# A change to a kernel

A Trainium2 kernel in Tile for eight cores. Each change is traced through the code before it is run; then its result is given, and at the end why.

## The inputs

From the reference program:

~~~python
D_MODEL = 2048
BATCH = 1
SEQ = 256
DEPTH = 1
GRID_W = 64
HEAD_DIM = 128
N_HEADS = D_MODEL // HEAD_DIM
N_HEADS_NA = N_HEADS // 4
N_HEADS_DIL = N_HEADS - N_HEADS_NA
W_NA = N_HEADS_NA * HEAD_DIM
W_DIL = N_HEADS_DIL * HEAD_DIM
NA_ROWS = 8
NA_COLS = 16
NA_QCOLS = 16
NA_KCOLS = NA_QCOLS + NA_COLS
DIL_PAIRS = ((128, 1), (512, 4), (2048, 16))
D_FF = 5632
PLE_DIM = 256
ROPE_THETA = 10000.0
EPS = 1e-6
NEG = -1e30
kernel_name = "hymba_style_na_dilated_macaron_encoder"
_drawn_inputs = setup_float32
def setup_float32(seed: int = 0) -> dict:
    key = jax.random.key(0)
    ks = jax.random.split(key, 24)
    D = D_MODEL
    f32 = jnp.float32
    def nrm(k, shape, scale):
        return jax.random.normal(k, shape, f32) * scale
    def gain(k):
        return 1.0 + 0.05 * jax.random.normal(k, (DEPTH, D), f32)
    return {
        "x": nrm(ks[0], (BATCH, SEQ, D), 1.0),
        "p": nrm(ks[1], (DEPTH, BATCH, SEQ, PLE_DIM), 1.0),
        "ffn1_pre_g": gain(ks[2]),
        "ffn1_w_gate": nrm(ks[3], (DEPTH, D, D_FF), D ** -0.5),
        "ffn1_w_up": nrm(ks[4], (DEPTH, D, D_FF), D ** -0.5),
        "ffn1_w_down": nrm(ks[5], (DEPTH, D_FF, D), D_FF ** -0.5),
        "ffn1_post_g": gain(ks[6]),
        "mix_pre_g": gain(ks[7]),
        "w_qkv": nrm(ks[8], (DEPTH, D, 3 * D), D ** -0.5),
        "na_rpb": nrm(ks[9], (DEPTH, N_HEADS_NA, 2 * NA_ROWS - 1, 2 * NA_COLS - 1), 0.1),
        "out_g": gain(ks[10]),
        "w_o": nrm(ks[11], (DEPTH, D, D), D ** -0.5),
        "mix_post_g": gain(ks[12]),
        "ffn2_pre_g": gain(ks[13]),
        "ffn2_w_gate": nrm(ks[14], (DEPTH, D, D_FF), D ** -0.5),
        "ffn2_w_up": nrm(ks[15], (DEPTH, D, D_FF), D ** -0.5),
        "ffn2_w_down": nrm(ks[16], (DEPTH, D_FF, D), D_FF ** -0.5),
        "ffn2_post_g": gain(ks[17]),
        "ple_pre_g": gain(ks[18]),
        "w_ple_gate": nrm(ks[19], (DEPTH, D, D), D ** -0.5),
        "w_ple_proj": nrm(ks[20], (DEPTH, PLE_DIM, D), PLE_DIM ** -0.5),
        "ple_post_g": gain(ks[21]),
    }
def setup_float32(seed=0):
    import zlib
    import numpy as np
    out = dict(_drawn_inputs(seed))
    spreads = {}
    factors = {'ffn2_pre_g': 2.84, 'ffn2_post_g': 4.12, 'ple_pre_g': 18.896, 'ple_post_g': 3.03}
    for name, (base, spread) in spreads.items():
        noise = np.random.default_rng([zlib.crc32(name.encode()), seed]).standard_normal(out[name].shape)
        drawn = base * np.exp(spread * noise) if base else spread * noise
        out[name] = __import__('jax').numpy.asarray(drawn.astype(out[name].dtype))
    for name, factor in factors.items():
        out[name] = (out[name] * factor).astype(out[name].dtype)
    return out
def setup_inputs():
    return {k: jnp.asarray(v).astype(jnp.bfloat16) for k, v in setup_float32(0).items()}
~~~

## The kernel

This version passes the check below. Parts that the changes do not touch are left out, as marked.

~~~python
import ml_dtypes
import numpy as np
import concourse.bass as bass
from concourse import mybir
BF = mybir.dt.bfloat16
F32 = mybir.dt.float32
U16 = mybir.dt.uint16
ACT = mybir.ActivationFunctionType
ALU = mybir.AluOpType
GR = [list(range(8))]
AX = ("core_a", "core_b", "hbm")
D, FF, SEQ, HD = 2048, 704, 256, 128
EPS = 1e-6
def input_shard_spec():
    col3, row3 = (None, None, AX), (None, AX, None)
    return {
        "ffn1_w_gate": col3,
        "ffn1_w_up": col3,
        "ffn1_w_down": row3,
        "ffn2_w_gate": col3,
        "ffn2_w_up": col3,
        "ffn2_w_down": row3,
# ... lines 23 to 32 left out
    mult = (np.abs(diff) <= 64).astype(np.float64)
# ... lines 34 to 46 left out
    hl = np.zeros((2, 128, 2, 2, 256), ml_dtypes.bfloat16)
# ... lines 48 to 53 left out
def _bf_tables():
# ... lines 55 to 57 left out
    out[:, 256:272] = np.tile(np.eye(16), (8, 1))
# ... lines 59 to 63 left out
def kernel(tc, ins, outs):
# ... lines 65 to 67 left out
    rot, hl = _tables()
    tabs = nc.inline_tensor(rot, name="tabs_rot")
    hltabs = nc.inline_tensor(hl, name="tabs_bias")
    btabs = nc.inline_tensor(bft, name="tabs_bf16")
    ftabs = nc.inline_tensor(flt, name="tabs_flip")
    E = mybir.EngineType
# ... lines 74 to 78 left out
    ):
        def ps(shape=(128, 512), dt=F32, tag="A"):
            return psum.tile(list(shape), dt, tag=tag, name="ps" + tag, bufs=6 if tag == "A" else 2)
        def sb(shape, dt, name, tag=None):
            return pool.tile(shape, dt, name=name, tag=tag or name)
        def wk(shape, dt, tag, bufs=2):
            return work.tile(list(shape), dt, tag=tag, name=tag, bufs=bufs)
        def load(dst, src, gate=None):
            d = nc.sync.dma_start(out=dst, in_=src)
            if gate is not None:
                tc.add_manual_dep(
                    d.ins,
                    gate.ins.name,
                    mybir.DependencyInfo(mybir.DependencyClass.Sync, mybir.DependencyReason.DATA),
                    reason="keep the DMA queues free for the exchange",
                )
            return d
        bt = sb([128, 272], BF, "bt")
        ident, ones, sel = bt[:, 0:128], bt[:, 128:256], bt[:, 256:272]
# ... lines 98 to 105 left out
        h1 = sb([128, 6, 256], BF, "h1")
# ... lines 107 to 116 left out
        gall = sb([98, 128], BF, "gall")
        def load_x(hf, c0, c1):
            load(xs[:, hf, c0:c1], ins["x"][0][128 * hf : 128 * hf + 128, c0:c1])
        load_x(0, 0, 512)
# ... lines 121 to 123 left out
        def gu_src(i):
            return (
                ins[f"ffn{i + 1}_w_gate"][0].rearrange("(k p) f -> p k f", p=128),
                ins[f"ffn{i + 1}_w_up"][0].rearrange("(k p) f -> p k f", p=128),
            )
        wg, wu = gu_src(0)
        def load_gu1(k0, k1):
            load(wgu[0][:, k0:k1, 0:704], wg[:, k0:k1, :])
            load(wgu[0][:, k0:k1, 768:1408], wu[:, k0:k1, 0:640])
        def load_mix(k0, k1):
            load(wgu[0][:, k0:k1, 704:768], wu[:, k0:k1, 640:704])
        gnames = ("ffn1_post_g", "mix_pre_g", "mix_post_g", "ffn2_pre_g", "ffn2_post_g", "ple_pre_g")
# ... lines 136 to 146 left out
        voff = nc.sync.snap(var * 128, min_val=0, max_val=128)
        xo = sb([32, D], BF, "xo", "S4")
        def load_gain(i):
            load(gall[16 * i : 16 * i + 16, :], ins[gnames[i]][0].rearrange("(a p) -> a p", p=128))
# ... lines 151 to 169 left out
        wq = [sb([128, 16, 256], BF, f"wq{i}") for i in range(3)]
        def load_wq(i, base, gate=None, ks=(0, 8), n=8):
            off = nc.sync.snap(pid * 256 + var * (1024 * (i + 1)) + base, min_val=0, max_val=6144 - 256)
            for a in ks:
                load(
                    wq[i][:, a : a + n],
                    ins["w_qkv"][0].rearrange("(k p) f -> p k f", p=128)[:, a : a + n, bass.ds(off, 256)],
                    gate,
                )
        load_wq(1, 512, None, (0,))
        tb = sb([128, 2, 256], F32, "tb")
        hl = sb([128, 2, 2, 256], BF, "hl")
# ... lines 182 to 196 left out
        rx = sb([128, 2], F32, "rx")
        rb = sb([128, 2, 128], F32, "rb")
        ssx = sb([128, 2, 2], F32, "ssx")
        jks = sb([128, 2, 2048], BF, "jks", "S2")
        warm(7)
        def gain():
            gp = ps((128, 16), BF, "B")
            nc.tensor.transpose(gp[:], g0[:], bt[0:16, 0:16])
            nc.vector.tensor_copy(g0T[:], gp[:])
        def x_sq(hf, c):
            cs = slice(512, 2048) if c else slice(0, 512)
            nc.scalar.activation(jks[:, hf, cs], xs[:, hf, cs], ACT.Square, accum_out=ssx[:, hf, c : c + 1])
        def x_in(hf, d4, step=2, hook=lambda: None):
            tk = slice(128 * hf, 128 * hf + 128)
            tp = ps((128, 4, 128), BF, "B")
            for i in range(4):
                dt = d4 * 4 + i
                nc.tensor.transpose(tp[:, i, :], xs[:, hf, 128 * dt : 128 * dt + 128], ident)
            hook()
            for i in range(0, 4, step):
                dt = d4 * 4 + i
                nc.vector.tensor_tensor(
                    u0[:, dt : dt + step, tk], tp[:, i : i + step], g0T[:, dt : dt + step].unsqueeze(2).to_broadcast([128, step, 128]), ALU.mult
                )
        def x_rstd():
            sx, lnx = wk([128, 2], F32, "ssb"), wk([128, 2], F32, "lnx")
            nc.vector.tensor_tensor(sx[:], ssx[:, :, 0], ssx[:, :, 1], ALU.add)
            nc.scalar.activation(lnx[:], sx[:], ACT.Ln, bias=eps[:], scale=1.0 / D)
            nc.scalar.activation(rx[:], lnx[:], ACT.Exp, scale=-0.5)
        def x_bc():
            hi, lo = wk([128, 2, 128], BF, "sil", 4), wk([128, 2, 128], BF, "sil", 4)
            p = ps((128, 2, 128), F32, "B")
            for hf in range(2):
                nc.vector.tensor_scalar(hi[:, hf, :], ident, rx[:, hf : hf + 1], None, ALU.mult)
                nc.vector.scalar_tensor_tensor(lo[:, hf, :], ident, rx[:, hf : hf + 1], hi[:, hf, :], ALU.mult, ALU.subtract)
            nc.tensor.matmul(p[:], lhsT=ones, rhs=hi[:], start=True, stop=False)
            nc.tensor.matmul(p[:], lhsT=ones, rhs=lo[:], start=False, stop=True)
            nc.vector.tensor_copy(rb[:], p[:])
        for c in range(2):
            for hf in range(2):
                x_sq(hf, c)
        rsr = [[sb([128, D], BF, f"rsr{hf}") for hf in range(2)]] * 3
        uag = [[sb([128, 2, 8, 128], BF, f"uag{hf}") for hf in range(2)]] * 3
        yag = [sb([128, 2, 8, 130], BF, f"yag{hf}") for hf in range(2)]
        sag = {k: sb([128, 2], BF, f"sag{k[0]}{k[1]}") for k in ((0, 0), (0, 1), (1, 0), (2, 0), (2, 1))}
        utc = [[None, None] for i in range(3)]
        shared = [t[:] for row in [rsr[0], uag[0], yag, list(sag.values())] for t in row]
        with tc.collective(replica_groups=GR, shared_outs=shared, sems=30) as cc:
            sems = list(cc.sems)
            parts = [None, None]
            held = {}
            def send(dst, src, raw=False, pair=None, **kw):
                first = held.pop(pair, None)
                r = first[0] if first else sems.pop()
                if raw:
                    inc = cc.remote_dma_broadcast_einops(dst.bitcast(U16), src.bitcast(U16), remote_sem=r, **kw)
                else:
                    inc = cc.remote_dma_broadcast_einops(dst, src, remote_sem=r, **kw)
                if pair is not None and not first:
                    held[pair] = (r, inc, dst)
                elif first:
                    cc.wait_inc(r, first[1] + inc, acquire=[first[2], dst])
                else:
                    cc.wait_inc(r, inc, acquire=[dst])
            def gu_lhs(i, j, m, k):
                c = 640 if j == 5 else 768 * m + 128 * j
                return wgu[i][:, k, c : c + 128]
            def evac(c, dst, src, r=None):
                if c % 2:
                    return nc.scalar.activation(dst, src, ACT.Copy, scale=1.0 if r is None else r)
                if r is not None:
                    return nc.vector.tensor_scalar(dst, src, r, None, ALU.mult)
                return nc.vector.tensor_copy(dst, src)
            pd = {}
            def down_c(i, hf, hh, c, hook=None, at=0, tags="AAAA"):
                if c == 0 and hf == 0:
                    parts[0] = sb([128, 2, D], BF, f"part{i}", "S3" if i else "S2")
                tk = slice(128 * hf, 128 * hf + 128)
                if c < 2:
                    pd[c] = ps(tag=tags[c])
                for j in range(5):
                    nc.tensor.matmul(
                        pd[c][:], lhsT=hh[:, j, tk], rhs=wdn[i][:, j, 512 * c : 512 * c + 512], start=c < 2 and j == 0,
                        stop=c > 1 and j == 4, skip_group_check=True,
                    )
                    if hook is not None and j == at:
                        hook()
                if c == 0:
                    return None
                if c == 1:
                    for a in range(2):
                        for b in range(2):
                            if a:
                                pd[2 + b] = ps(tag=tags[2 + b])
                            rows = slice(64 * b, 64 * b + 64)
                            nc.tensor.matmul(
                                pd[2 * a + b][:], lhsT=hh[rows, 5, tk], rhs=wdt[rows, a], start=a == 1, stop=a == 0, skip_group_check=True
                            )
                cut = 1 if i == 0 and hf else 2
                for e in (0, 1) if c == 1 else (c,):
                    z = evac(e, parts[0][:, hf, 512 * e : 512 * e + 512], pd[e][:], rx[:, hf : hf + 1] if i == 0 else sag[1, 0][:].bitcast(F32) if hf == 0 else None)
                if i and hf:
                    if c:
                        a2a(i, hf, 512 * c if c > 1 else 0, 512 * c + 512)
                elif c == cut:
                    a2a(i, hf, 0, 512 * cut + 512)
                elif c == 3:
                    a2a(i, hf, 512 * cut + 512, 2048)
                return z
            def a2a(i, hf, c0, c1):
                cs = slice(c0, c1)
                send(rsr[i][hf][:, cs], parts[0][:, hf, cs], rearrange="R (S t) d -> S (R t) d")
            def ag(i, hf, n, src):
                send(uag[i][hf][:, n], src.rearrange("p a b -> p (a b)"), pair=(i, hf) if (i, hf) in ((1, 1), (2, 0)) else None, repeat="R p f -> S p R f")
            def bc_tok(g):
                return g.unsqueeze(2).to_broadcast([128, 16, 16])
            def bc_dt(r):
                return r.unsqueeze(1).to_broadcast([128, 16, 16])
            def rstd(p):
                ln, r = wk([128, 16], F32, "ln"), wk([128, 16], F32, "rstd")
                nc.scalar.activation(ln[:], p, ACT.Ln, bias=eps[:], scale=1.0 / D)
                nc.scalar.activation(r[:], ln[:], ACT.Exp, scale=-0.5)
                return r
            def rstd_dve(p, fill=lambda: None, rows=128, cols=16):
                x, t, r = (wk([128, 16], F32, n)[0:rows, 0:cols] for n in ("ln", "nt", "rstd"))
                I32 = mybir.dt.int32
                nc.vector.tensor_scalar(x, p, 1.0 / D, EPS, ALU.mult, ALU.add)
                nc.vector.tensor_scalar(t.bitcast(I32), x.bitcast(I32), 1, None, ALU.logical_shift_right)
                fill()
                nc.vector.tensor_scalar(r.bitcast(I32), t.bitcast(I32), -1.0, float(0x5F3759DF), ALU.mult, ALU.add)
                for _ in range(2):
                    fill()
                    nc.vector.tensor_tensor(t, r, r, ALU.mult)
                    fill()
                    nc.vector.scalar_tensor_tensor(t, t, -0.5, x, ALU.mult, ALU.mult)
                    fill()
                    nc.vector.scalar_tensor_tensor(r, t, 1.5, r, ALU.add, ALU.mult)
                return r
            def bcast_d(r):
                hi, lo = wk([128, 128], BF, "sil", 4), wk([128, 128], BF, "sil", 4)
                nc.vector.tensor_scalar(hi[:], ident, r, None, ALU.mult)
                nc.vector.scalar_tensor_tensor(lo[:], ident, r, hi[:], ALU.mult, ALU.subtract)
                return hi, lo
            def bcast_p(hl_):
                p = ps((128, 128), F32, "B")
                nc.tensor.matmul(p[:], lhsT=ones, rhs=hl_[0][:], start=True, stop=False)
                nc.tensor.matmul(p[:], lhsT=ones, rhs=hl_[1][:], start=False, stop=True)
                return p
            def rope_k(hf, p):
                tk = slice(128 * hf, 128 * hf + 128)
                nc.vector.tensor_tensor(tb[:, :, tk], tb[:, :, tk], p[:].unsqueeze(1).to_broadcast([128, 2, 128]), ALU.mult)
            def rope_q(hf):
                tk = slice(128 * hf, 128 * hf + 128)
                nc.vector.tensor_scalar(tq[:, :, tk], tb[:, :, tk], -(HD**-0.5), None, ALU.mult)
            class Boundary:
                def __init__(s, i, hf):
                    s.i, s.hf = i, hf
                    s.late = (i, hf) in sag
                    s.hidden = (i, hf) in ((1, 1), (2, 0))
                    s.quick = (i, hf) in ((0, 1), (1, 0))
                def red(s, sq):
                    s.rd = wk([128, 16], F32, "red")
                    nc.vector.tensor_reduce(s.rd[:], sq[:].rearrange("p a t -> p t a"), mybir.AxisListType.X, ALU.add)
                def red1(s):
                    s.red(s.sq)
                def red2(s):
                    s.red(s.sq2)
                def ssum(s, dst, sq, column=False):
                    if s.hidden:
                        if column:
                            nc.tensor.matmul(dst, lhsT=s.rd[:], rhs=ones32[:, 0:1], start=True, stop=True, skip_group_check=True)
                        else:
                            nc.tensor.matmul(dst, lhsT=ones32[:], rhs=s.rd[:], start=True, stop=True, skip_group_check=True)
                        return
                    for dt in range(16):
                        nc.tensor.matmul(
                            dst, lhsT=sq[:, dt, :] if column else ones, rhs=ones[:, 0:1] if column else sq[:, dt, :],
                            start=dt == 0, stop=dt == 15, skip_group_check=True,
                        )
                def R(s, hook=None):
                    i, hf = s.i, s.hf
                    s.p = ps((128, 256), F32, "B")
                    s.fp = s.p[:].rearrange("p (a t) -> p a t", a=16)
                    for dt in range(16):
                        if dt == 12 and hook is not None:
                            hook()
                        nc.tensor.matmul(s.fp[:, dt, :], lhsT=rsr[i][hf][:, 128 * dt : 128 * dt + 128], rhs=sel, start=True, stop=True)
                    s.sq = wk([128, 16, 16], BF, "sq", 4)
                    nc.scalar.activation(s.sq[:], s.fp, ACT.Square)
                    s.fg = wk([128, 16, 16], F32, "fg", 2)
                    if s.quick:
                        s.fgg, s.hg = wk([128, 16, 16], F32, "fgg", 1), wk([128, 16, 16], F32, "hg", 2)
                        nc.vector.tensor_tensor(s.hg[:], hT[:, hf], bc_tok(gpre[i]), ALU.mult)
                    z = nc.vector.tensor_tensor(s.fg[:], s.fp, bc_tok(gpost[i]), ALU.mult)
                    if s.quick:
                        nc.vector.tensor_tensor(s.fgg[:], s.fg[:], bc_tok(gpre[i]), ALU.mult)
                    return z
                def N1m(s):
                    s.q = ps((128, 32), F32, "B")
                    s.ssum(s.q[:, 0:16], s.sq)
                def N1(s, hook=None, fill=None):
                    s.N1m()
                    return s.N1r(hook, fill)
                def N1r(s, hook=None, fill=None, mid=None):
                    i, hf = s.i, s.hf
                    p1 = s.q[:, 0:16]
                    r = rstd(p1)[:] if fill is None and not s.hidden else rstd_dve(p1, fill or (lambda: None))
                    if hook is not None:
                        hook()
                    def rr(n):
                        return r.unsqueeze(1).to_broadcast([128, n, 16])
                    s.sq2 = wk([128, 16, 16], BF, "sq", 4)
                    if s.late:
                        s.hs = wk([128, 16, 16], BF, "us", 2)
                    lo, hi = slice(0, 8), slice(8, 16)
                    if i == 2:
                        for n, dd in enumerate((lo, hi)):
                            nc.vector.tensor_tensor(s.fg[:, dd], s.fg[:, dd], rr(8), ALU.mult)
                            z = nc.vector.tensor_tensor(s.hs[:, dd], hT[:, hf, dd], s.fg[:, dd], ALU.add)
                            ag(i, hf, n, s.hs[:, dd])
                        nc.scalar.activation(s.sq2[:], s.hs[:], ACT.Square)
                        return z
                    if s.quick:
                        nc.vector.tensor_tensor(s.fgg[:, lo], s.fgg[:, lo], rr(8), ALU.mult)
                        nc.vector.tensor_tensor(s.hs[:, lo], s.hg[:, lo], s.fgg[:, lo], ALU.add)
                        ag(i, hf, 0, s.hs[:, lo])
                        nc.vector.tensor_tensor(s.fgg[:, hi], s.fgg[:, hi], rr(8), ALU.mult)
                        if mid is None:
                            nc.vector.tensor_tensor(s.fg[:], s.fg[:], rr(16), ALU.mult)
                        z = nc.vector.tensor_tensor(s.hs[:, hi], s.hg[:, hi], s.fgg[:, hi], ALU.add)
                        ag(i, hf, 1, s.hs[:, hi])
                        if mid is not None:
                            mid()
                            nc.vector.tensor_tensor(s.fg[:], s.fg[:], rr(16), ALU.mult)
                    else:
                        nc.vector.tensor_tensor(s.fg[:], s.fg[:], rr(16), ALU.mult)
                    nc.vector.tensor_tensor(hT[:, hf], hT[:, hf], s.fg[:], ALU.add)
                    nc.scalar.activation(s.sq2[:], hT[:, hf], ACT.Square)
                    if s.quick:
                        return z
                    if s.late:
                        for n, dd in enumerate((lo, hi)):
                            z = nc.vector.tensor_tensor(
                                s.hs[:, dd], hT[:, hf, dd], gpre[i][:, dd].unsqueeze(2).to_broadcast([128, 8, 16]), ALU.mult
                            )
                            ag(i, hf, n, s.hs[:, dd])
                        return z
                    s.hg = wk([128, 16, 16], F32, "hg", 2)
                    nc.vector.tensor_tensor(s.hg[:], hT[:, hf], bc_tok(gpre[i]), ALU.mult)
                def N2m(s):
                    if s.late:
                        s.ssum(s.q[0:16, 16:17], s.sq2, True)
                    else:
                        s.ssum(s.q[:, 16:32], s.sq2)
                def N2(s):
                    s.N2m()
                    return s.N2r()
                def N2r(s, fill=lambda: None):
                    i, hf = s.i, s.hf
                    if not s.late:
                        p2 = s.q[:, 16:32]
                        r2 = rstd_dve(p2, fill)
                        us = wk([128, 16, 16], BF, "us", 2)
                        for n in range(2):
                            dd = slice(8 * n, 8 * n + 8)
                            z = nc.vector.tensor_tensor(us[:, dd], s.hg[:, dd], r2.unsqueeze(1).to_broadcast([128, 8, 16]), ALU.mult)
                            ag(i, hf, n, us[:, dd])
                        return z
                    p2 = s.q[0:16, 16:17]
                    s1 = wk([16, 2], BF, "s1", 2)
                    if s.hidden:
                        r = rstd_dve(p2, fill, rows=16, cols=1)
                    else:
                        ln, r = wk([16, 1], F32, "ln1"), wk([16, 1], F32, "r1")
                        nc.scalar.activation(ln[:], p2, ACT.Ln, bias=eps[0:16], scale=1.0 / D)
                        nc.scalar.activation(r[:], ln[:], ACT.Exp, scale=-0.5)
                        r = r[:]
                    z = nc.vector.tensor_scalar(s1[:].bitcast(F32), r, -1.0 if (i, hf) == (2, 0) else 1.0, None, ALU.mult)
                    send(sag[i, hf][:], s1[:], raw=True, repeat="R t f -> S (R t) f")
                    return z
                def Xp(s, a):
                    i, hf = s.i, s.hf
                    if a == 0:
                        utc[i][hf] = sb([128, 16, 128], BF, f"utc{i}{hf}", f"utc{hf}")
                    n, o = a // 8, a % 8
                    nc.vector.tensor_copy(
                        utc[i][hf][:, a : a + 4, :].rearrange("p a (r t) -> p a r t", r=8),
                        uag[i][hf][:, n].rearrange("p r (a t) -> p a r t", a=8)[:, o : o + 4],
                    )
                def X(s):
                    for a in range(0, 16, 4):
                        s.Xp(a)
            B = [[Boundary(i, hf) for hf in range(2)] for i in range(3)]
            def ut(i, hf, dt):
                return utc[i][hf][:, dt, :]
            acc = [[ps((128, 2, 2, 128)) for _ in range(3)] for _ in range(2)]
            def ffn1(hf, k0, k1, hook=None, at=(), ms=(0, 1)):
                for j in range(6):
                    for m in ms:
                        if j == 5 and m:
                            continue
                        for k in range(k0, k1):
                            nc.tensor.matmul(
                                acc[hf][j // 2][:, j % 2, m, :], lhsT=gu_lhs(0, j, m, k), rhs=u0[:, k, 128 * hf : 128 * hf + 128],
                                start=k == 0 and m == 0 and j % 2 == 0, stop=k == 15, skip_group_check=True,
                            )
                    if j in at:
                        hook[at.index(j)]()
            def ffn1_both(k0, k1):
                for m in range(2):
                    for hf in range(2):
                        for j in range(5):
                            for k in range(k0, k1):
                                nc.tensor.matmul(
                                    acc[hf][j // 2][:, j % 2, m, :], lhsT=gu_lhs(0, j, m, k), rhs=u0[:, k, 128 * hf : 128 * hf + 128],
                                    start=False, stop=False, skip_group_check=True,
                                )
                for hf in range(2):
                    for k in range(k0, k1):
                        nc.tensor.matmul(
                            acc[hf][2][:, 1, 0, :], lhsT=gu_lhs(0, 5, 0, k), rhs=u0[:, k, 128 * hf : 128 * hf + 128],
                            start=False, stop=False, skip_group_check=True,
                        )
            gr, sl = {}, {}
            def am1_gd(hf, t):
                gr[t] = wk([128, 2, 128], F32, "f1", 5)
                nc.vector.tensor_tensor(gr[t][:], acc[hf][t][:, :, 0, :], rb[:, hf].unsqueeze(1).to_broadcast([128, 2, 128]), ALU.mult)
            def am1_ga(hf, t):
                sl[t] = wk([128, 2, 128], BF, "sil", 4)
                if t < 2:
                    nc.scalar.activation(sl[t][:], gr[t][:], ACT.Silu)
                else:
                    nc.scalar.activation(sl[t][:, 0], gr[t][:, 0], ACT.Silu)
                    nc.scalar.activation(sl[t][64:128, 1], gr[t][0:64, 1], ACT.Silu)
            def am1_g(hf, t):
                am1_gd(hf, t)
                am1_ga(hf, t)
            def am1_h(hf, t):
                tk = slice(128 * hf, 128 * hf + 128)
                if t < 2:
                    nc.vector.tensor_tensor(h1[:, 2 * t : 2 * t + 2, tk], acc[hf][t][:, :, 1, :], sl[t][:], ALU.mult)
                else:
                    nc.vector.tensor_tensor(h1[:, 4, tk], acc[hf][2][:, 0, 1, :], sl[t][:, 0], ALU.mult)
                    for b in range(2):
                        nc.vector.tensor_tensor(h1[64 * b : 64 * b + 64, 5, tk], acc[hf][2][64:128, 1, 0, :], sl[t][64:128, 1], ALU.mult)
            x_in(0, 0, hook=gain)
            warm(1)
# ... lines 544 to 567 left out
            for t in range(3):
                am1_g(0, t)
                am1_h(0, t)
            ffn1(1, 10, 13)
            hT = sb([128, 2, 16, 16], F32, "hT")
            gps = ps((128, 98), BF, "B")
            nc.tensor.transpose(gps[:], gall[:], bt[0:98, 0:98])
            gT = sb([128, 98], F32, "gT")
            nc.vector.tensor_copy(gT[:], gps[:])
            gh = sb([128, 2, 16], F32, "gh")
            nc.vector.tensor_scalar(gh[:, 0, :], gT[:, 0:16], 0.5, None, ALU.mult)
            nc.vector.tensor_scalar(gh[:, 1, :], gT[:, 64:80], 0.5, None, ALU.mult)
            gpost = (gh[:, 0, :], gT[:, 32:48], gh[:, 1, :])
            gpre = (gT[:, 16:32], gT[:, 48:64])
            gple, outg = gT[:, 80:96], gT[:, 96:98]
            for c in range(4):
                z = down_c(0, 0, h1, c, tags="AAAB")
            xop = ps((128, 16, 32), BF, "B")
            for dt in range(16):
                nc.tensor.transpose(xop[:, dt, :], xo[:, 128 * dt : 128 * dt + 128], bt[0:32, 0:32])
            for hf in range(2):
                nc.vector.tensor_copy(hT[:, hf], xop[:, :, 16 * hf : 16 * hf + 16])
            load(flip[:], ftabs[bass.ds(voff, 128), :])
            load_rp()
            load_wq(1, 512, z, (8,))
            load(tb[:].rearrange("p a b -> p (a b)"), tabs[bass.ds(voff, 128), :])
            load_wq(0, 0)
            wo = sb([128, 2, D], BF, "wo", "S1")
            wo_src = ins["w_o"][0].rearrange("(e p) d -> p e d", p=128)
            todo = []
            def fill():
                if todo:
                    todo.pop(0)()
            def late():
                am1_gd(1, 1)
                B[0][0].R()
                am1_ga(1, 1)
                am1_h(1, 1)
            def first():
                am1_g(1, 0)
                am1_h(1, 0)
            ffn1(1, 13, 16, (first, late), (1, 3))
            am1_g(1, 2)
            todo.extend((lambda: None, lambda: am1_h(1, 2)))
            B[0][0].N1(fill=fill)
            nc.scalar.preload_act_table_set("natural_log_exp_and_others")
            down_c(0, 1, h1, 0)
            z = down_c(0, 1, h1, 1)
            load_wq(2, 1024, z, (0,), 4)
            down_c(0, 1, h1, 2, lambda: B[0][0].N2(), 3)
            z = down_c(0, 1, h1, 3)
            load_wq(2, 1024, z, (4,), 4)
            load_wq(2, 1024, None, (8,))
            load(hl[:].rearrange("p a b c -> p (a b c)"), hltabs[bass.ds(voff, 128), :])
            wpp = sb([128, 2, 256], BF, "wpp")
            pin = sb([128, 2, 256], BF, "pin")
            gpl = sb([128, 256], BF, "gpl")
            wgu[1] = sb([128, 16, 2 * FF], BF, "wgu2", "wgu1")
            wdn[1] = sb([128, 5, D], BF, "wd2", "wd1")
            wg, wu = gu_src(1)
            def load_gu2(w, m, c0, c1, ks, n, gate=None):
                for a in ks:
                    load(wgu[1][:, a : a + n, 768 * m + c0 : 768 * m + c1], w[:, a : a + n, c0:c1], gate)
                    gate = None
            warm(2)
            qk = [sb([128, 2, 256 - 128 * m], BF, f"qk{m}") for m in range(2)]
            kab = sb([128, 2, 2, 128], BF, "kab")
            vt = sb([128, 2, 256], BF, "vt")
            def qk_mm(m, hf, e, p, hooks={}):
                for k in range(16):
                    if k in hooks:
                        hooks[k]()
                    nc.tensor.matmul(p[:, e, :], lhsT=wq[m][:, k, 128 * e : 128 * e + 128], rhs=ut(0, hf, k), start=k == 0, stop=k == 15)
            def rope(m, hf, p, later=False):
                tk = slice(128 * hf, 128 * hf + 128)
                ct, st = (tb[:, 0, tk], tb[:, 1, tk]) if m else (tq[:, 0, tk], tq[:, 1, tk])
                if m and hf:
                    ra, rb = kab[:, 0], kab[:, 1]
                else:
                    ra, rb = (wk([128, 2, 128], F32, "f1", 5)[:] for _ in range(2))
                def m1():
                    nc.vector.tensor_tensor(ra, p[:], ct.unsqueeze(1).to_broadcast([128, 2, 128]), ALU.mult)
                def m2(a):
                    lo, hi = (0, 64) if a == 0 else (64, 0)
                    nc.vector.tensor_tensor(rb[lo : lo + 64], p[hi : hi + 64], st[hi : hi + 64].unsqueeze(1).to_broadcast([64, 2, 128]), ALU.mult)
                def add(eng=nc.vector):
                    eng.tensor_tensor(qk[m][:, :, tk], ra, rb, ALU.add)
                if later:
                    return m1, m2, add
                m1()
                m2(0)
                m2(1)
                return add
            def v_mm(hf, hooks={}, k0=0, k1=16, p=None):
                p = p or ps((128, 256))
                for k in range(k0, k1):
                    if k in hooks:
                        hooks[k]()
                    nc.tensor.matmul(p[:], lhsT=ut(0, hf, k), rhs=wq[2][:, k, :], start=k == 0, stop=k == 15)
                if k1 == 16:
                    nc.scalar.activation(vt[:, hf, :], p[:], ACT.Copy, scale=sag[0, hf][:].bitcast(F32))
                return p
            def bias_mm(hf):
                t = []
                for e in range(2):
                    p = ps((128, 256))
                    nc.tensor.matmul(p[:], lhsT=flip[:], rhs=rp[:, hf, e].rearrange("p a b -> p (a b)"), start=True, stop=False, skip_group_check=True)
                    for c in range(2):
                        nc.tensor.matmul(p[:], lhsT=ident, rhs=hl[:, c, hf], start=False, stop=False, skip_group_check=True)
                    t.append(p)
                return t
            class Attention:
                def __init__(s, hf):
                    s.hf, s.tk = hf, slice(128 * hf, 128 * hf + 128)
                def Sm(s):
                    for e in range(2):
                        for rhs, ks in ((qk[1][:, e, 0:128], slice(0, 128)), (kab[:, 0, e], slice(128, 256)), (kab[:, 1, e], slice(128, 256))):
                            nc.tensor.matmul(s.sc[e][:, ks], lhsT=qk[0][:, e, s.tk], rhs=rhs, start=False, stop=True, skip_group_check=True)
                    s.mx = wk([128, 2], F32, "mx")
                    s.pr = wk([128, 2, 256], BF, "b1", 4)
                    s.pt = wk([128, 4, 128], BF, "b1", 4)
                def Se(s, e):
                    nc.vector.tensor_reduce(s.mx[:, e : e + 1], s.sc[e][:], mybir.AxisListType.X, ALU.min)
                    nc.scalar.activation(s.pr[:, e, :], s.sc[e][:], ACT.Exp, bias=s.mx[:, e : e + 1], scale=-1.0)
                def S(s):
                    s.Sm()
                    s.Se(0)
                    s.Se(1)
                def T(s, e):
                    tp = ps((128, 2, 128), BF)
                    for kt in range(2):
                        nc.tensor.transpose(tp[:, kt, :], s.pr[:, e, 128 * kt : 128 * kt + 128], ident)
                    nc.vector.tensor_copy(s.pt[:, 2 * e : 2 * e + 2, :], tp[:])
                def AV(s):
                    s.po, dn = ps((128, 256)), ps((128, 256))
                    s.op = s.po[:].rearrange("p (e q) -> p e q", e=2)
                    for e in range(2):
                        for kt in range(2):
                            nc.tensor.matmul(
                                s.op[:, e, :], lhsT=vt[:, kt, 128 * e : 128 * e + 128], rhs=s.pt[:, 2 * e + kt, :], start=kt == 0, stop=kt == 1
                            )
                    for e in range(2):
                        for kt in range(2):
                            nc.tensor.matmul(
                                dn[:, 128 * e : 128 * e + 128], lhsT=ones, rhs=s.pt[:, 2 * e + kt, :], start=kt == 0, stop=kt == 1
                            )
                    s.sq, s.sd = wk([128, 256], BF, "sqo", 1), wk([128, 256], BF, "sqd", 1)
                    nc.scalar.activation(s.sq[:], s.po[:], ACT.Square)
                    nc.scalar.activation(s.sd[:], dn[:], ACT.Square, scale=float(np.sqrt(EPS)))
                def Nm(s):
                    s.sp2 = ps((128, 256))
                    nc.tensor.matmul(s.sp2[:], lhsT=ones, rhs=s.sq[:], start=True, stop=False)
                    nc.tensor.matmul(s.sp2[:], lhsT=ones, rhs=s.sd[:], start=False, stop=True)
                def Nr(s):
                    ln, s.ro = wk([128, 256], F32, "f1", 5), wk([128, 2, 128], F32, "f1", 5)
                    nc.scalar.activation(ln[:], s.sp2[:], ACT.Ln, scale=1.0 / HD)
                    nc.scalar.activation(s.ro[:].rearrange("p a b -> p (a b)"), ln[:], ACT.Exp, scale=-0.5)
                def No(s):
                    s.on = wk([128, 2, 128], BF, "on")
                    for e in range(2):
                        nc.vector.scalar_tensor_tensor(s.on[:, e, :], s.op[:, e, :], outg[:, e : e + 1], s.ro[:, e, :], ALU.mult, ALU.mult)
                def O(s, c):
                    if s.hf == 0 and c == 0:
                        parts[0] = sb([128, 2, D], BF, "partm", "S3")
                    p = ps()
                    for e in range(2):
                        nc.tensor.matmul(p[:], lhsT=s.on[:, e, :], rhs=wo[:, e, 512 * c : 512 * c + 512], start=e == 0, stop=e == 1)
                    z = evac(1, parts[0][:, s.hf, 512 * c : 512 * c + 512], p[:])
                    if c % 2:
                        a2a(1, s.hf, 512 * c - 512, 512 * c + 512)
                    return z
            T = [Attention(hf) for hf in range(2)]
            def tables(hf, h):
                rope_k(hf, bcast_p(h))
            B[0][0].X()
            pk = ps((128, 2, 128))
            hl0 = bcast_d(sag[0, 0][:].bitcast(F32))
            qk_mm(1, 0, 0, pk)
            qk_mm(1, 0, 1, pk, {4: lambda: tables(0, hl0), 10: B[0][1].R})
            pq = ps((128, 2, 128))
            adds = []
            qk_mm(0, 0, 0, pq, {4: B[0][1].N1})
            m1, m2, add = rope(1, 0, pk, True)
            m1()
            m2(0)
            qk_mm(0, 0, 1, pq)
            adds.append(add)
            pv = v_mm(0, {}, 0, 8)
            B[0][1].N2m()
            B[0][1].Xp(0)
            B[0][1].Xp(4)
            m2(1)
            B[0][1].Xp(8)
            B[0][1].Xp(12)
            z = B[0][1].N2r()
            rope_q(0)
            m1, m2, add = rope(0, 0, pq, True)
            m1()
            load(wo[:, 0], wo_src[:, 0], z)
            load(wo[:, 1], wo_src[:, 1])
            load_gu2(wg, 0, 0, 256, (0, 8), 8)
            load_gu2(wu, 1, 0, 256, (0, 8), 8)
            load_gu2(wg, 0, 256, 704, (0,), 4)
            pk = ps((128, 2, 128))
            qk_mm(1, 1, 0, pk)
            qk_mm(1, 1, 1, pk)
            m2(0)
            m2(1)
            adds.append(add)
            hl1 = bcast_d(sag[0, 1][:].bitcast(F32))
            tables(1, hl1)
            rope(1, 1, pk)
            for f in adds:
                f(nc.gpsimd)
            v_mm(0, {}, 8, 16, pv)
            T[0].sc = bias_mm(0)
            v_mm(1, {4: T[0].S, 13: lambda: T[0].T(0)})
            rope_q(1)
            T[0].T(1)
            pq = ps((128, 2, 128))
            qk_mm(0, 1, 0, pq, {4: T[0].AV, 14: T[0].Nm})
            qk_mm(0, 1, 1, pq)
            T[0].Nr()
            T[0].No()
            rope(0, 1, pq)()
            T[1].sc = bias_mm(1)
            for c in range(4):
                z = T[0].O(c)
            load_gu2(wg, 0, 256, 704, (4, 8), 4, z)
            T[1].S()
            warm(2)
            T[1].T(0)
            T[1].T(1)
            B[1][0].R()
            T[1].AV()
            B[1][0].N1m()
            T[1].Nm()
            warm(3)
            z = B[1][0].N1r(T[1].Nr, mid=T[1].No)
            load_gu2(wg, 0, 256, 704, (12,), 4, z)
            load_gu2(wu, 1, 256, 640, (0, 4), 4)
            T[1].O(0)
            T[1].O(1)
            B[1][0].Xp(0)
            B[1][0].Xp(4)
# ... lines 813 to 819 left out
            load_gu2(wu, 1, 256, 640, (8, 12), 4, z)
            load(wgu[1][:, :, 704:768], wu[:, :, 640:704])
            load_dn(1, 0, zo)
            load(pin[:], ins["p"][0][0].rearrange("(t p) f -> p t f", p=128))
            load(wpp[:], ins["w_ple_proj"][0].rearrange("(k p) f -> p k f", p=128))
            load(gpl[:], ins["ple_post_g"][0].unsqueeze(0).to_broadcast([128, 256]))
            load_dn(1, 1)
            load_dn(1, 2)
            load_dn(1, 3)
            gate_ps = {}
            def gu2(hf, j, halves=False, **hooks):
                p, n = ps((128, 2, 128)), 0
                ms = range(2 if j < 5 else 1)
                for k0, k1 in ((0, 8), (8, 16)) if halves else ((0, 16),):
                    for m in ms:
                        for k in range(k0, k1):
                            f = hooks.get(f"at{n}")
                            if f is not None:
                                f()
                            nc.tensor.matmul(
                                p[:, m, :], lhsT=gu_lhs(1, j, m, k), rhs=ut(1, hf, k), start=k == 0 and m == 0, stop=k == 15, skip_group_check=True
                            )
                            n += 1
                gate_ps[hf, j] = p
            am2_sil = {}
            def am2a(hf, j):
                p = gate_ps[hf, j]
                g = p[:, 0, :]
                if not hf:
                    gr = wk([128, 128], F32, "f1", 5)
                    nc.vector.tensor_tensor(gr[:], g, rb[:, 0, :], ALU.mult)
                    g = gr[:]
                sil = am2_sil[hf, j] = wk([128, 128], BF, "sil", 4)
# ... lines 853 to 863 left out
            def am2(hf, j):
                am2a(hf, j)
                am2b(hf, j)
            def rb2():
                p = bcast_p(bcast_d(sag[1, 0][:].bitcast(F32)))
                nc.vector.tensor_copy(rb[:, 0, :], p[:])
            gu2(0, 0, True)
            gu2(0, 1, at26=rb2)
            am2(0, 0)
            am2(0, 1)
            def r11():
                B[1][1].R()
                B[1][1].red1()
            gu2(0, 2, at8=r11)
            gu2(0, 3, at3=B[1][1].N1m)
            todo.extend((lambda: None, lambda: am2a(0, 2), lambda: None, lambda: am2b(0, 2)))
            B[1][1].N1r(hook=lambda: am2a(0, 3), fill=fill)
            am2b(0, 3)
            wpg = sb([128, 16, 256], BF, "wpg", "S2")
# ... lines 883 to 905 left out
            def scale1():
                if wk_:
                    k = wk_.pop(0)
                    nc.vector.tensor_scalar(wpg[:, k, :], wpg[:, k, :], gple[:, k : k + 1], None, ALU.mult)
# ... lines 910 to 938 left out
            class Ple:
                def __init__(s, hf):
                    s.hf = hf
# ... lines 942 to 953 left out
                def y0(s):
                    if not s.hf:
                        nc.vector.tensor_scalar(s.ex[:], s.ex[:], 3.0e38, 1.0, ALU.min, ALU.add)
                        nc.vector.reciprocal(s.ex[:], s.ex[:])
                        s.sg = s.ex
                def y1(s, n):
                    hf, cs = s.hf, slice(128 * n, 128 * n + 128)
                    s.yv = wk([128, 128], BF, "yv")
                    nc.vector.tensor_tensor(s.yv[:], s.sg[:], pp[:, hf, cs], ALU.mult)
                    nc.vector.tensor_tensor(s.ys[:, n, 0:128], s.sg[:], ppg[:, hf, cs], ALU.mult)
                def y2(s, n):
                    junk = wk([128, 128], BF, "junk")
                    z = nc.scalar.activation(junk[:], s.yv[:], ACT.Square, accum_out=s.ys[:, n, 128:130].bitcast(F32))
                    send(yag[s.hf][:, n], s.ys[:, n], raw=True, pair=("y", s.hf), repeat="R p f -> S p R f")
                    return z
                def y(s, n):
                    s.y0()
                    s.y1(n)
                    s.y2(n)
                o = ()
                def H(s, c0=0, c1=4):
                    s.o = list(s.o)
                    for c in range(c0, c1):
# ... lines 977 to 999 left out
                def ob(s):
                    if parts[1] is None:
                        parts[1] = sb([128, 2, D], BF, "ob", "wq0")
                    return parts[1][:, s.hf]
                def act(s, c):
                    nc.tensor.matmul(
                        s.o[c][:].rearrange("p (r n f) -> p n r f", r=2, n=2), lhsT=s.dg[:], rhs=yag[s.hf][:, :, 2 * c : 2 * c + 2, 0:128],
                        start=False, stop=True, skip_group_check=True,
                    )
                    nc.scalar.activation(s.ob()[:, 512 * c : 512 * c + 512], s.o[c][:], ACT.Copy)
                def dve(s, c, r):
# ... lines 1011 to 1014 left out
                    )
                def store(s, c0, c1, gate=None):
                    load(out[128 * s.hf : 128 * s.hf + 128, c0:c1], s.ob()[:, c0:c1], gate)
            L = [Ple(hf) for hf in range(2)]
# ... lines 1019 to 1033 left out
            def s1():
                B[2][1].N2r()
                nc.scalar.preload_act_table_set("sigmoid_and_others")
# ... lines 1037 to 1069 left out
~~~

## The check

Each version is built for the chip and then run in the instruction-level simulator with its race detector on. The run must end, and the outputs must be finite and agree with the reference within bounds. A version can fail by a data race, a semaphore race, a deadlock, NaN or inf, wrong values, a read of memory that it has not written, or a refusal by the build. The simulator fills memory that was never written with NaN and refuses most reads of bytes that still belong to an earlier tile. Tile gives a tile its slot at its first write; tiles of one tag take their slots in the order in which the code first writes them, while other ready work may be reordered; a deadlock over slots is found when the kernel is built.

## Change 1, to the kernel above

~~~diff
--- before.py
+++ after.py
@@ -292,20 +292,20 @@
                             nc.tensor.matmul(
                                 pd[2 * a + b][:], lhsT=hh[rows, 5, tk], rhs=wdt[rows, a], start=a == 1, stop=a == 0, skip_group_check=True
                             )
-                cut = 1 if i == 0 and hf else 2
+                cut = 2
                 for e in (0, 1) if c == 1 else (c,):
                     z = evac(e, parts[0][:, hf, 512 * e : 512 * e + 512], pd[e][:], rx[:, hf : hf + 1] if i == 0 else sag[1, 0][:].bitcast(F32) if hf == 0 else None)
-                if i and hf:
+                if hf:
                     if c:
                         a2a(i, hf, 512 * c if c > 1 else 0, 512 * c + 512)
                 elif c == cut:
-                    a2a(i, hf, 0, 512 * cut + 512)
+                    a2a(i, hf, 0, 512 * cut + 512, i)
                 elif c == 3:
-                    a2a(i, hf, 512 * cut + 512, 2048)
+                    a2a(i, hf, 512 * cut + 512, 2048, i)
                 return z
-            def a2a(i, hf, c0, c1):
+            def a2a(i, hf, c0, c1, pair=False):
                 cs = slice(c0, c1)
-                send(rsr[i][hf][:, cs], parts[0][:, hf, cs], rearrange="R (S t) d -> S (R t) d")
+                send(rsr[i][hf][:, cs], parts[0][:, hf, cs], pair=("a", i, hf) if pair else None, rearrange="R (S t) d -> S (R t) d")
             def ag(i, hf, n, src):
                 send(uag[i][hf][:, n], src.rearrange("p a b -> p (a b)"), pair=(i, hf) if (i, hf) in ((1, 1), (2, 0)) else None, repeat="R p f -> S p R f")
             def bc_tok(g):
@@ -592,33 +592,33 @@
             load_wq(1, 512, z, (8,))
             load(tb[:].rearrange("p a b -> p (a b)"), tabs[bass.ds(voff, 128), :])
             load_wq(0, 0)
+            load(hl[:].rearrange("p a b c -> p (a b c)"), hltabs[bass.ds(voff, 128), :])
             wo = sb([128, 2, D], BF, "wo", "S1")
             wo_src = ins["w_o"][0].rearrange("(e p) d -> p e d", p=128)
             todo = []
             def fill():
                 if todo:
                     todo.pop(0)()
+            def first():
+                am1_gd(1, 0)
+                am1_ga(1, 0)
             def late():
                 am1_gd(1, 1)
-                B[0][0].R()
                 am1_ga(1, 1)
-                am1_h(1, 1)
-            def first():
-                am1_g(1, 0)
                 am1_h(1, 0)
             ffn1(1, 13, 16, (first, late), (1, 3))
-            am1_g(1, 2)
-            todo.extend((lambda: None, lambda: am1_h(1, 2)))
-            B[0][0].N1(fill=fill)
+            am1_gd(1, 2)
+            am1_h(1, 1)
+            B[0][0].R()
+            am1_ga(1, 2)
+            am1_h(1, 2)
+            down_c(0, 1, h1, 0, B[0][0].N1m, 2)
+            B[0][0].N1r(fill=fill)
             nc.scalar.preload_act_table_set("natural_log_exp_and_others")
-            down_c(0, 1, h1, 0)
             z = down_c(0, 1, h1, 1)
-            load_wq(2, 1024, z, (0,), 4)
             down_c(0, 1, h1, 2, lambda: B[0][0].N2(), 3)
             z = down_c(0, 1, h1, 3)
-            load_wq(2, 1024, z, (4,), 4)
-            load_wq(2, 1024, None, (8,))
-            load(hl[:].rearrange("p a b c -> p (a b c)"), hltabs[bass.ds(voff, 128), :])
+            load_wq(2, 1024, z)
             wpp = sb([128, 2, 256], BF, "wpp")
             pin = sb([128, 2, 256], BF, "pin")
             gpl = sb([128, 256], BF, "gpl")
@@ -645,11 +645,11 @@
                     ra, rb = kab[:, 0], kab[:, 1]
                 else:
                     ra, rb = (wk([128, 2, 128], F32, "f1", 5)[:] for _ in range(2))
-                def m1():
-                    nc.vector.tensor_tensor(ra, p[:], ct.unsqueeze(1).to_broadcast([128, 2, 128]), ALU.mult)
-                def m2(a):
+                def m1(eng=nc.vector):
+                    eng.tensor_tensor(ra, p[:], ct.unsqueeze(1).to_broadcast([128, 2, 128]), ALU.mult)
+                def m2(a, eng=nc.vector):
                     lo, hi = (0, 64) if a == 0 else (64, 0)
-                    nc.vector.tensor_tensor(rb[lo : lo + 64], p[hi : hi + 64], st[hi : hi + 64].unsqueeze(1).to_broadcast([64, 2, 128]), ALU.mult)
+                    eng.tensor_tensor(rb[lo : lo + 64], p[hi : hi + 64], st[hi : hi + 64].unsqueeze(1).to_broadcast([64, 2, 128]), ALU.mult)
                 def add(eng=nc.vector):
                     eng.tensor_tensor(qk[m][:, :, tk], ra, rb, ALU.add)
                 if later:
@@ -704,16 +704,16 @@
                     for e in range(2):
                         for kt in range(2):
                             nc.tensor.matmul(
-                                s.op[:, e, :], lhsT=vt[:, kt, 128 * e : 128 * e + 128], rhs=s.pt[:, 2 * e + kt, :], start=kt == 0, stop=kt == 1
+                                dn[:, 128 * e : 128 * e + 128], lhsT=ones, rhs=s.pt[:, 2 * e + kt, :], start=kt == 0, stop=kt == 1
                             )
                     for e in range(2):
                         for kt in range(2):
                             nc.tensor.matmul(
-                                dn[:, 128 * e : 128 * e + 128], lhsT=ones, rhs=s.pt[:, 2 * e + kt, :], start=kt == 0, stop=kt == 1
+                                s.op[:, e, :], lhsT=vt[:, kt, 128 * e : 128 * e + 128], rhs=s.pt[:, 2 * e + kt, :], start=kt == 0, stop=kt == 1
                             )
                     s.sq, s.sd = wk([128, 256], BF, "sqo", 1), wk([128, 256], BF, "sqd", 1)
+                    nc.scalar.activation(s.sd[:], dn[:], ACT.Square, scale=float(np.sqrt(EPS)))
                     nc.scalar.activation(s.sq[:], s.po[:], ACT.Square)
-                    nc.scalar.activation(s.sd[:], dn[:], ACT.Square, scale=float(np.sqrt(EPS)))
                 def Nm(s):
                     s.sp2 = ps((128, 256))
                     nc.tensor.matmul(s.sp2[:], lhsT=ones, rhs=s.sq[:], start=True, stop=False)
@@ -733,8 +733,10 @@
                     for e in range(2):
                         nc.tensor.matmul(p[:], lhsT=s.on[:, e, :], rhs=wo[:, e, 512 * c : 512 * c + 512], start=e == 0, stop=e == 1)
                     z = evac(1, parts[0][:, s.hf, 512 * c : 512 * c + 512], p[:])
-                    if c % 2:
-                        a2a(1, s.hf, 512 * c - 512, 512 * c + 512)
+                    if s.hf and c % 2:
+                        a2a(1, 1, 512 * c - 512, 512 * c + 512, True)
+                    elif not s.hf and c:
+                        a2a(1, 0, 512 * c if c > 1 else 0, 512 * c + 512)
                     return z
             T = [Attention(hf) for hf in range(2)]
             def tables(hf, h):
@@ -745,24 +747,26 @@
             qk_mm(1, 0, 0, pk)
             qk_mm(1, 0, 1, pk, {4: lambda: tables(0, hl0), 10: B[0][1].R})
             pq = ps((128, 2, 128))
-            adds = []
             qk_mm(0, 0, 0, pq, {4: B[0][1].N1})
-            m1, m2, add = rope(1, 0, pk, True)
+            k1, k2, kadd = rope(1, 0, pk, True)
+            k1(nc.gpsimd)
+            k2(0, nc.gpsimd)
+            qk_mm(0, 0, 1, pq)
+            rope_q(0)
+            m1, m2, add = rope(0, 0, pq, True)
             m1()
-            m2(0)
-            qk_mm(0, 0, 1, pq)
-            adds.append(add)
-            pv = v_mm(0, {}, 0, 8)
+            pv = v_mm(0, {}, 0, 10)
             B[0][1].N2m()
             B[0][1].Xp(0)
             B[0][1].Xp(4)
-            m2(1)
+            m2(0)
             B[0][1].Xp(8)
             B[0][1].Xp(12)
             z = B[0][1].N2r()
-            rope_q(0)
-            m1, m2, add = rope(0, 0, pq, True)
-            m1()
+            k2(1, nc.gpsimd)
+            kadd(nc.gpsimd)
+            m2(1)
+            add()
             load(wo[:, 0], wo_src[:, 0], z)
             load(wo[:, 1], wo_src[:, 1])
             load_gu2(wg, 0, 0, 256, (0, 8), 8)
@@ -771,21 +775,15 @@
             pk = ps((128, 2, 128))
             qk_mm(1, 1, 0, pk)
             qk_mm(1, 1, 1, pk)
-            m2(0)
-            m2(1)
-            adds.append(add)
             hl1 = bcast_d(sag[0, 1][:].bitcast(F32))
             tables(1, hl1)
             rope(1, 1, pk)
-            for f in adds:
-                f(nc.gpsimd)
-            v_mm(0, {}, 8, 16, pv)
             T[0].sc = bias_mm(0)
-            v_mm(1, {4: T[0].S, 13: lambda: T[0].T(0)})
+            v_mm(0, {15: T[0].S}, 10, 16, pv)
+            v_mm(1, {9: lambda: T[0].T(0), 13: lambda: T[0].T(1)})
             rope_q(1)
-            T[0].T(1)
             pq = ps((128, 2, 128))
-            qk_mm(0, 1, 0, pq, {4: T[0].AV, 14: T[0].Nm})
+            qk_mm(0, 1, 0, pq, {3: T[0].AV, 13: T[0].Nm})
             qk_mm(0, 1, 1, pq)
             T[0].Nr()
             T[0].No()
~~~

### Trace

1. The hunks, in diff order.
 - `down_c`: `cut = 2`; hf 1 now sends on c = 1, 2, 3 for both FFNs; hf 0 passes `i` as the pairing flag. Touches `parts[0]`, `rsr`, collective semaphores.
 - `a2a`: new `pair` argument, key `("a", i, hf)`.
 - Loads: the `hl` load moves up; `load_wq(2, ...)` becomes two gated halves.
 - FFN1 tail: `first` and `late` are reshuffled, `B[0][0].R` comes after `am1_h(1, 1)`, `N1m` becomes a hook inside `down_c(0, 1, h1, 0)`, and `todo` gets no entries. Touches tags "A", "B", "f1", "sil".
 - `rope`: `m1` and `m2` take an `eng`.
 - `AV`: the `dn` matmuls run before the `s.op` ones, and `sd` before `sq`.
 - `O`: hf 1 is paired, hf 0 sends three times.
 - QKV schedule: `k1(nc.gpsimd)`, `k2(0, nc.gpsimd)`, `k2(1, nc.gpsimd)`, `kadd(nc.gpsimd)`; `v_mm(0)` is split at 10; `S`, `T`, `AV`, `Nm` hooks move.

2. Does `down_c` still send each column once? For hf 0, c = 2 sends 0:1536 and c = 3 sends 1536:2048. For hf 1, c = 0 returns early; c = 1 evacuates e = 0 and 1 and sends 0:1024; c = 2 sends 1024:1536; c = 3 sends 1536:2048. Each range is evacuated before its send. Coverage is complete and disjoint.

3. Does the semaphore list of 30 still suffice? Old a2a pops: FFN1 2 + 2, attention 2 + 2, FFN2 2 + 3 = 13. New: FFN1 hf 0 has `i` = 0, so no pairing, 2; FFN1 hf 1, 3; attention hf 0 at c = 1, 2, 3, 3; attention hf 1 paired, 1; FFN2 hf 0 paired, 1; FFN2 hf 1, 3. That is 13 again. The other sends are unchanged, so the total does not move.

4. Can two pairs collide in `held`? `wdn[1]` and `gu_lhs(1, ...)` make FFN2's index 1, giving key `("a", 1, 0)`. Attention hf 1 gives `("a", 1, 1)`. Boundary pairs use two-element keys. The first send stores `(r, inc, dst)`; the second pops it and waits for `first[1] + inc`, acquiring both destinations. The wait needs the sum of both increments, so neither send alone can meet it.

5. Are the moved loads safe? `hl` is its own tile, and its readers in `bias_mm` come later in the code. `load_wq(2, 1024, z)` uses ks (0, 8) with n = 8, covering k 0:16, with `z` from `down_c(0, 1, h1, 3)`. All 16 rows are still written before `v_mm` reads `wq[2]`.

6. Is everything in the FFN1 tail written before it is read? After `ffn1(1, 13, 16, ...)`, `gr[0]`, `sl[0]`, `gr[1]`, `sl[1]` and `h1` j = 0, 1 exist. Then come `am1_gd(1, 2)`, `am1_h(1, 1)`, `R`, `am1_ga(1, 2)`, `am1_h(1, 2)`. So `h1` j = 0..5 is written before `down_c(0, 1, h1, 0)` reads j = 0..4. The t = 0 multiply follows both `first` and its `sl[0]`.

7. Does the `N1m` hook at j = 2 disturb the open group of `pd[0]`? `s.q` is tag "B" and `pd[0]` is tag "A"; two live PSUM tiles occupy different banks, so the zero region of one does not reach the other. `N1r(fill=fill)` finds `todo` empty; `fill` is still not None, so `rstd_dve` runs with no-op calls, reading `s.q` after the hook wrote it.

8. `rope`'s new `eng`: which memory does the GpSimd form touch? The call is `qk_mm(1, 0, 1, pk, ...)`, then `k1, k2, kadd = rope(1, 0, pk, True)`, then `k1(nc.gpsimd)`. Here `pk = ps((128, 2, 128))`, and `ps` returns `psum.tile(...)`; `qk_mm` writes it by `nc.tensor.matmul(p[:, e, :], ...)`, and a matmul can only target PSUM. So `p` is a PSUM operand.

9. `k1(nc.gpsimd)` therefore issues `eng.tensor_tensor(ra, p[:], ct..., ALU.mult)` with `eng` = GpSimd and in0 in PSUM. `k2(0, nc.gpsimd)` and `k2(1, nc.gpsimd)` read `p[64:128]` and `p[0:64]` of the same bank on that engine. The Trainium skill's PSUM page says GpSimd cannot touch PSUM and has no read port there, and that a GpSimd instruction with a PSUM operand fails the back end's verifier. No line copies `pk` to SBUF first. The engine is named explicitly, so no automatic engine choice can route it to VectorE. This is met on every schedule.

10. Contrast with the old GpSimd use: `f(nc.gpsimd)` called only `add`, whose operands `ra`, `rb` are `wk` tiles and whose output is `qk[m]`, all made in `work` and `pool`. Those came from SBUF. `kadd(nc.gpsimd)` is of that legal kind; only `k1` and `k2` are not.

11. Remaining places, briefly. In `AV`, `dn` and `s.po` are separate tiles, so swapping their matmul order keeps each group whole. `O` on hf 0 sends 0:1024, 1024:1536, 1536:2048, complete. The "f1" tag holds ra and rb for k and ra and rb for q: 4 of 5 slots before their adds run. The split `v_mm(0)` starts with k = 0 and stops with k = 15 in `pv`, and `vt[:, 0]` is written at k1 == 16, before `AV`.

12. In `v_mm(0, {15: T[0].S}, ...)`, `Sm` reads `qk[0]`, `qk[1]` and `kab`: `kadd`, `add` and `rope(1, 1, pk)` all stand earlier, and `bias_mm(0)` has opened `s.sc`. "A" tiles then live: `pv` and two score tiles, plus transients, within 6. `T(0)` and `T(1)` at k = 9 and 13 follow `Se`, and `AV` at k = 3 follows both.

13. Weighing: the send ranges, semaphore budget, pairing and dataflow order all close. What stands is `k1(nc.gpsimd)` and `k2(..., nc.gpsimd)`, three GpSimd instructions with a PSUM source. That is an illegal operand, independent of schedule and data, met while the kernel is being built. The forecast is a refusal by the build.

Verdict before the run: the build refuses it (chance of passing: 3 in 100).

### Result

The version was refused by the build.

~~~text
ValueError: I-1017 (InstTensorTensor): ins[0], tensor 'psA_898', is in PSUM, which the Pool engine (nc.gpsimd) cannot read or write, and the compiler refuses it. Issue this instruction on nc.vector or nc.scalar, or give it a tensor in SBUF
~~~

## Trying a fix

Step 9 found this. I-1017 is a Pool `InstTensorTensor`; its `ins[0]`, `psA_898`, is the tag "A" tile passed as `p`, likely `k1`'s. Both `k2` calls have the same slip. All three need VectorE, which reads PSUM without an SBUF copy; `kadd(nc.gpsimd)` can stay.

~~~diff
--- before.py
+++ after.py
@@ -750,6 +750,6 @@
             qk_mm(0, 0, 0, pq, {4: B[0][1].N1})
             k1, k2, kadd = rope(1, 0, pk, True)
-            k1(nc.gpsimd)
-            k2(0, nc.gpsimd)
+            k1()
+            k2(0)
             qk_mm(0, 0, 1, pq)
             rope_q(0)
@@ -764,5 +764,5 @@
             B[0][1].Xp(12)
             z = B[0][1].N2r()
-            k2(1, nc.gpsimd)
+            k2(1)
             kadd(nc.gpsimd)
             m2(1)
~~~

The defaults put the three PSUM reads on VectorE, and the only GpSimd work left in this rope adds SBUF tiles. `pk` stays live until `k2(1)`, beside `pq` and `pv`, three of six "A" slots; "f1" holds four of five. The send count is unchanged at 13. The build stopped before any simulation, so the new pairs and the moved hooks are untested; a fault among them is the remaining risk, judged small. Chance of passing: 86 in 100.

The patched version passed the check.

The run confirms that with `k1` and both `k2` calls on VectorE the version builds and passes; the patched version was not run on a chip. The patch cures the fault and adds no wait. It gives up the multiplies of this rope on GpSimd and leaves `eng` of `m1` and `m2` unused. "The send count is unchanged at 13" is false: 13 counts the semaphores popped; the a2a sends rise from 13 to 15.

## Why change 1 failed

GpSimd has no path to PSUM in either direction. The rule is in the message and in the Trainium skill's page on PSUM. It depends on the operand's memory alone, so no wait, order or data can make such an instruction legal. Before the change `m1` and `m2` were written on `nc.vector`, which may read PSUM, and only `add`, whose tiles are in SBUF, was ever given to `nc.gpsimd`.

On a chip. The build refuses this version, so no program exists and nothing reaches a chip.

The trace in hindsight. The forecast was right. Steps 8 and 9 decided it, and step 10 rightly kept `kadd` apart.

The count in step 3 holds when it is done again, as semaphores taken from the list: old 2 + 2 + 2 + 2 + 2 + 3 = 13 and new 2 + 3 + 3 + 1 + 1 + 3 = 13. The two paired cases make two sends each on one semaphore.

The refused build settled none of the doubts on sends, pairing and dataflow in steps 2 to 7 and 11 to 12. The patched version keeps those parts as the change wrote them and passed, so the check found no fault in them together; no run tested one of them alone. Step 7 leaned on `rstd_dve` as printed, not on left-out lines.

To carry over. When a change moves an instruction to `nc.gpsimd`, trace every operand, including those captured by a closure, to the pool that allocated it; one from a PSUM pool is refused.
